# First sublayer's full modulated activations: producer moved from GpSimd to ScalarE, with new semaphore counts for the right-hand sums and an earlier Silu table preload

A Trainium2 kernel in raw Bass, reviewed for correctness before it was run.

## The reference

~~~python
import math
import jax, jax.numpy as jnp
from jax import lax
import numpy as np
D_MODEL = 1024
BATCH = 1
SEQ = 512
DEPTH = 2
N_MIXERS = 2
D_FF = 2816
EPS = 1e-6
A_HEADS = 4
A_DK = 128
A_DV = 256
A_QK = A_HEADS * A_DK
A_V = A_HEADS * A_DV
A_CONV = 4
A_CHUNK = 64
A_PROJ = 2 * A_QK + 2 * A_V + 2 * A_HEADS
B_HEADS = 4
B_DH = 128
B_DV = 2 * B_DH
B_QK = B_HEADS * 2 * B_DH
B_V = B_HEADS * B_DV
B_PROJ = 2 * B_QK + B_V
ROPE_THETA = 500000.0
ROPE_DIM = B_DH // 4
Q_BLOCK = 128
N_A = (DEPTH + 1) // 2
N_B = DEPTH // 2
kernel_name = "hybrid_mlstm_diffattn_macaron_adaln"
def rmsnorm(x, g):
    x32 = x.astype(jnp.float32)
    y = x32 * lax.rsqrt(jnp.mean(x32 * x32, -1, keepdims=True) + EPS)
    return (y * g.astype(jnp.float32)).astype(x.dtype)
def modulate(x, g, shift, scale):
    return rmsnorm(x, g) * (1.0 + scale[:, None, :]) + shift[:, None, :]
def swiglu(h, w13, w2):
    gate, up = jnp.split(h @ w13, 2, axis=-1)
    return (jax.nn.silu(gate) * up) @ w2
def rope_partial(x, cos, sin):
    half = ROPE_DIM // 2
    c = cos[:, :, None, None, :]
    s = sin[:, :, None, None, :]
    x1 = x[..., :half]
    x2 = x[..., half:ROPE_DIM]
    return jnp.concatenate([x1 * c - x2 * s, x2 * c + x1 * s, x[..., ROPE_DIM:]], axis=-1)
def mlstm_cell(q, k, v, log_i, log_f):
    nb, H, S, dk = q.shape
    dv = v.shape[-1]
    L = A_CHUNK
    nc = S // L
    def to_chunks(t):
        return jnp.moveaxis(t.reshape(nb, H, nc, L, *t.shape[3:]), 2, 0)
    xs = tuple(to_chunks(t) for t in (q, k, v, log_i, log_f))
    causal = jnp.tril(jnp.ones((L, L), dtype=bool))
    def step(carry, inp):
        C, n, m = carry
        qc, kc, vc, ic, fc = inp
        b = jnp.cumsum(fc, axis=-1)
        a = b + m[..., None]
        dlog = jnp.where(causal, b[..., :, None] - b[..., None, :] + ic[..., None, :], -jnp.inf)
        m_t = jnp.maximum(a, dlog.max(-1))
        dw = jnp.exp(dlog - m_t[..., None])
        inter = jnp.exp(a - m_t)
        s = jnp.einsum('bhtd,bhsd->bhts', qc, kc) * dw
        num = inter[..., None] * jnp.einsum('bhtd,bhvd->bhtv', qc, C) + jnp.einsum('bhts,bhsv->bhtv', s, vc)
        den = inter * jnp.einsum('bhtd,bhd->bht', qc, n) + s.sum(-1)
        h = num / jnp.maximum(jnp.abs(den), jnp.exp(-m_t))[..., None]
        b_last = b[..., -1]
        wlog = b_last[..., None] - b + ic
        m_new = jnp.maximum(b_last + m, wlog.max(-1))
        decay = jnp.exp(b_last + m - m_new)
        w = jnp.exp(wlog - m_new[..., None])
        C_new = decay[..., None, None] * C + jnp.einsum('bhs,bhsv,bhsd->bhvd', w, vc, kc)
        n_new = decay[..., None] * n + jnp.einsum('bhs,bhsd->bhd', w, kc)
        return (C_new, n_new, m_new), h
    init = (jnp.zeros((nb, H, dv, dk), jnp.float32),
            jnp.zeros((nb, H, dk), jnp.float32),
            jnp.zeros((nb, H), jnp.float32))
    _, hs = lax.scan(step, init, xs)
    return jnp.moveaxis(hs, 0, 2).reshape(nb, H, S, dv)
def mlstm_mixer(h, w_in, conv_w, conv_b, b_if, norm_g, w_out):
    nb, S, _ = h.shape
    p = h @ w_in
    qk, v, o, gates = jnp.split(p, [2 * A_QK, 2 * A_QK + A_V, 2 * A_QK + 2 * A_V], axis=-1)
    qk = lax.conv_general_dilated(qk, conv_w[:, None, :], window_strides=(1,),
                                  padding=[(A_CONV - 1, 0)],
                                  dimension_numbers=('NWC', 'WIO', 'NWC'),
                                  feature_group_count=2 * A_QK) + conv_b
    qk = jax.nn.silu(qk)
    q, k = jnp.split(qk, 2, axis=-1)
    def heads(t, d):
        return t.reshape(nb, S, A_HEADS, d).transpose(0, 2, 1, 3).astype(jnp.float32)
    q = heads(q, A_DK)
    k = heads(k, A_DK) * (A_DK ** -0.5)
    v = heads(v, A_DV)
    gates = (gates + b_if).astype(jnp.float32).transpose(0, 2, 1)
    log_i = gates[:, :A_HEADS]
    log_f = jax.nn.log_sigmoid(gates[:, A_HEADS:])
    hh = mlstm_cell(q, k, v, log_i, log_f).transpose(0, 2, 1, 3)
    hh = hh * lax.rsqrt(jnp.mean(hh * hh, -1, keepdims=True) + EPS)
    hh = hh.reshape(nb, S, A_V) * norm_g.astype(jnp.float32)
    y = (jax.nn.sigmoid(o.astype(jnp.float32)) * hh).astype(h.dtype)
    return y @ w_out
def diff_attn_mixer(h, cos, sin, w_in, lam, norm_g, w_out, lam_init):
    nb, S, _ = h.shape
    p = h @ w_in
    q, k, v = jnp.split(p, [B_QK, 2 * B_QK], axis=-1)
    q = rope_partial(q.reshape(nb, S, B_HEADS, 2, B_DH).astype(jnp.float32), cos, sin) * (B_DH ** -0.5)
    k = rope_partial(k.reshape(nb, S, B_HEADS, 2, B_DH).astype(jnp.float32), cos, sin)
    v = v.reshape(nb, S, B_HEADS, B_DV).astype(jnp.float32).transpose(0, 2, 1, 3)
    lf = lam.astype(jnp.float32)
    lam_full = jnp.exp(jnp.sum(lf[0] * lf[1])) - jnp.exp(jnp.sum(lf[2] * lf[3])) + lam_init
    q = q.transpose(0, 2, 3, 1, 4)
    k = k.transpose(0, 2, 3, 1, 4)
    n_blk = S // Q_BLOCK
    qb = jnp.moveaxis(q.reshape(nb, B_HEADS, 2, n_blk, Q_BLOCK, B_DH), 3, 0)
    k_idx = jnp.arange(S)
    def block(args):
        qblk, bi = args
        q_idx = bi * Q_BLOCK + jnp.arange(Q_BLOCK)
        s = jnp.einsum('bhcqd,bhckd->bhcqk', qblk, k)
        s = jnp.where(k_idx[None, :] <= q_idx[:, None], s, -jnp.inf)
        pr = jax.nn.softmax(s, axis=-1)
        a = pr[:, :, 0] - lam_full * pr[:, :, 1]
        return jnp.einsum('bhqk,bhkd->bhqd', a, v)
    o = lax.map(block, (qb, jnp.arange(n_blk)))
    o = jnp.moveaxis(o, 0, 2).reshape(nb, B_HEADS, S, B_DV).transpose(0, 2, 1, 3)
    o = o * lax.rsqrt(jnp.mean(o * o, -1, keepdims=True) + EPS) * norm_g.astype(jnp.float32) * (1.0 - lam_init)
    return o.reshape(nb, S, B_V).astype(h.dtype) @ w_out
def setup_inputs(seed: int = 0) -> dict:
    key = jax.random.key(seed)
    ks = jax.random.split(key, 24)
    f32 = jnp.float32
    def nrm(k, shape, scale):
        return jax.random.normal(k, shape, f32) * scale
    x = nrm(ks[0], (BATCH, SEQ, D_MODEL), 1.0)
    c = nrm(ks[1], (BATCH, D_MODEL), 1.0)
    offs = jax.random.randint(ks[2], (BATCH, 1), 0, 1024, dtype=jnp.int32)
    positions = (offs + jnp.arange(SEQ, dtype=jnp.int32)[None, :]).astype(jnp.int32)
    ada_w = nrm(ks[3], (DEPTH, D_MODEL, 9 * D_MODEL), 0.3 * D_MODEL ** -0.5)
    ada_base = jnp.zeros((DEPTH, 3, 3, D_MODEL), f32).at[:, :, 2, :].set(1.0)
    ada_b = (ada_base + nrm(ks[4], (DEPTH, 3, 3, D_MODEL), 0.02)).reshape(DEPTH, 9 * D_MODEL)
    norm_g = 1.0 + nrm(ks[5], (DEPTH, 3, D_MODEL), 0.02)
    ffn_w13 = nrm(ks[6], (DEPTH, 2, D_MODEL, 2 * D_FF), D_MODEL ** -0.5)
    ffn_w2 = nrm(ks[7], (DEPTH, 2, D_FF, D_MODEL), D_FF ** -0.5)
    a_w_in = nrm(ks[8], (N_A, D_MODEL, A_PROJ), D_MODEL ** -0.5)
    a_conv_w = nrm(ks[9], (N_A, A_CONV, 2 * A_QK), A_CONV ** -0.5)
    a_conv_b = nrm(ks[10], (N_A, 2 * A_QK), 0.02)
    i_bias = nrm(ks[11], (N_A, A_HEADS), 0.1)
    f_bias = jnp.linspace(3.0, 6.0, A_HEADS, dtype=f32)[None, :] + nrm(ks[12], (N_A, A_HEADS), 0.1)
    a_b_if = jnp.concatenate([i_bias, f_bias], axis=-1)
    a_norm_g = 1.0 + nrm(ks[13], (N_A, A_V), 0.02)
    a_w_out = nrm(ks[14], (N_A, A_V, D_MODEL), A_V ** -0.5)
    b_w_in = nrm(ks[15], (N_B, D_MODEL, B_PROJ), D_MODEL ** -0.5)
    b_lam = nrm(ks[16], (N_B, 4, B_DH), 0.1)
    b_norm_g = 1.0 + nrm(ks[17], (N_B, B_DV), 0.02)
    b_w_out = nrm(ks[18], (N_B, B_V, D_MODEL), B_V ** -0.5)
    final_g = 1.0 + nrm(ks[19], (D_MODEL,), 0.02)
    return {"x": x, "c": c, "positions": positions, "ada_w": ada_w, "ada_b": ada_b,
            "norm_g": norm_g, "ffn_w13": ffn_w13, "ffn_w2": ffn_w2,
            "a_w_in": a_w_in, "a_conv_w": a_conv_w, "a_conv_b": a_conv_b, "a_b_if": a_b_if,
            "a_norm_g": a_norm_g, "a_w_out": a_w_out,
            "b_w_in": b_w_in, "b_lam": b_lam, "b_norm_g": b_norm_g, "b_w_out": b_w_out,
            "final_g": final_g}
def reference(x, c, positions, ada_w, ada_b, norm_g, ffn_w13, ffn_w2,
              a_w_in, a_conv_w, a_conv_b, a_b_if, a_norm_g, a_w_out,
              b_w_in, b_lam, b_norm_g, b_w_out, final_g):
    inv_freq = ROPE_THETA ** (-jnp.arange(0, ROPE_DIM, 2, dtype=jnp.float32) / ROPE_DIM)
    ang = positions.astype(jnp.float32)[..., None] * inv_freq
    cos, sin = jnp.cos(ang), jnp.sin(ang)
    cond = jax.nn.silu(c)
    for i in range(DEPTH):
        ada = (cond @ ada_w[i] + ada_b[i]).reshape(-1, 3, 3, D_MODEL)
        h = modulate(x, norm_g[i, 0], ada[:, 0, 0], ada[:, 0, 1])
        x = x + 0.5 * ada[:, 0, 2, None, :] * swiglu(h, ffn_w13[i, 0], ffn_w2[i, 0])
        h = modulate(x, norm_g[i, 1], ada[:, 1, 0], ada[:, 1, 1])
        j = i // N_MIXERS
        if i % N_MIXERS == 0:
            y = mlstm_mixer(h, a_w_in[j], a_conv_w[j], a_conv_b[j], a_b_if[j], a_norm_g[j], a_w_out[j])
        else:
            lam_init = 0.8 - 0.6 * math.exp(-0.3 * i)
            y = diff_attn_mixer(h, cos, sin, b_w_in[j], b_lam[j], b_norm_g[j], b_w_out[j], lam_init)
        x = x + ada[:, 1, 2, None, :] * y
        h = modulate(x, norm_g[i, 2], ada[:, 2, 0], ada[:, 2, 1])
        x = x + 0.5 * ada[:, 2, 2, None, :] * swiglu(h, ffn_w13[i, 1], ffn_w2[i, 1])
    return rmsnorm(x, final_g)
_drawn_inputs = setup_inputs
def setup_inputs(seed=0):
    import zlib
    import numpy as np
    out = dict(_drawn_inputs(seed))
    spreads = {}
    factors = {'a_conv_b': 8.0, 'a_norm_g': 12.773, 'b_norm_g': 23.937, 'final_g': 7.907}
    for name, (base, spread) in spreads.items():
        noise = np.random.default_rng([zlib.crc32(name.encode()), seed]).standard_normal(out[name].shape)
        drawn = base * np.exp(spread * noise) if base else spread * noise
        out[name] = __import__('jax').numpy.asarray(drawn.astype(out[name].dtype))
    for name, factor in factors.items():
        out[name] = (out[name] * factor).astype(out[name].dtype)
    return out
~~~

## The kernel before

This version passed the check below.

Parts that the change does not touch are left out, as marked.

~~~python
import math
from contextlib import ExitStack
import numpy as np
import concourse.bass as bass
from concourse import mybir
F32 = mybir.dt.float32
F32R = mybir.dt.float32r
I32 = mybir.dt.int32
ALU = mybir.AluOpType
ACT = mybir.ActivationFunctionType
AX = mybir.AxisListType
P = 128
D = 1024
S = 512
FF = 2816
KT = D // P
FT = FF // P
ST = S // P
HEADS = 4
DK = 128
DV = 256
TAPS = 4
EPS = 1e-6
LAYERS = 2
SUBS = 3 * LAYERS
ROPE_DIM = DK // 4
HALF = ROPE_DIM // 2
ROPE_THETA = 500000.0
LAM_INIT = 0.8 - 0.6 * math.exp(-0.3 * 1)
MASKED = -1e30
SLOTS = 4
RAWS = 2
# ... lines 33 to 36 left out
UNITS_A = 8 + 1 + 8 + 8 + 8
UNITS_B = 16 + 8 + 8
PLAIN = (8, 4, 4, 4)
FAST = tuple(FT - n for n in PLAIN)
FAST_SLOTS = 4
UNITS = tuple(2 * n + FAST_SLOTS * m + NW2 for n, m in zip(PLAIN, FAST))
U_F0 = 0
U_A = U_F0 + UNITS[0]
U_F1 = U_A + UNITS_A
U_F2 = U_F1 + UNITS[1]
U_B = U_F2 + UNITS[2]
U_F3 = U_B + UNITS_B
U_FFN = (U_F0, U_F1, U_F2, U_F3)
U_FAST = tuple(u + 2 * n for u, n in zip(U_FFN, PLAIN))
W_FFN = tuple(u + FAST_SLOTS * m for u, m in zip(U_FAST, FAST))
FAST_BEFORE = tuple(sum(FAST[:p]) for p in range(4))
HALF_BEFORE = tuple(n // 2 for n in FAST_BEFORE)
# ... lines 54 to 58 left out
T_A = more_uses(T_F0, *[PLAIN[0] // 2] * 4)
T_A_OUT = more_uses(T_A, 8, 8, 8, 8)
T_F1 = more_uses(T_A_OUT, 2, 2, 3, 3)
T_F2 = more_uses(T_F1, *[PLAIN[1] // 2] * 4)
T_B = more_uses(T_F2, *[PLAIN[2] // 2] * 4)
T_B_OUT = more_uses(T_B, 10, 10, 18, 18)
T_F3 = more_uses(T_B_OUT, 2, 2, 3, 3)
T_FFN = (T_F0, T_F1, T_F2, T_F3)
O_F0 = (0, 0)
O_A = more_uses(O_F0, 5, 4)
O_A_OUT = more_uses(O_A, HEADS, HEADS)
O_F1 = more_uses(O_A_OUT, 1, 1)
O_F2 = more_uses(O_F1, 5, 4)
O_B = more_uses(O_F2, 5, 4)
O_B_OUT = more_uses(O_B, 2 * HEADS, 2 * HEADS)
O_F3 = more_uses(O_B_OUT, 1, 1)
O_FFN = (O_F0, O_F1, O_F2, O_F3)
N_FFN = (0, 2, 3, 5)
SQUARES = (KT + 1, KT + 4, KT + 1, KT + 1, KT + 4, KT + 1)
SQ_BASE = tuple(sum(SQUARES[:r]) for r in range(SUBS))
ADD_BASE = tuple(SQ_BASE[r] + r for r in range(SUBS))
Q_F0 = 0
Q_A = Q_F0 + KT
Q_A_OUT = Q_A + 2 * KT
Q_F1 = Q_A_OUT + KT
Q_F2 = Q_F1 + 2 * KT
Q_B = Q_F2 + 2 * KT
Q_B_OUT = Q_B + 2 * KT
Q_F3 = Q_B_OUT + KT
Q_RESULT = Q_F3 + 2 * KT
Q_IN = (Q_F0, Q_A, Q_F1, Q_F2, Q_B, Q_F3, Q_RESULT)
HALVES = tuple(SQ_BASE[r] - KT * r for r in range(SUBS))
QK_TILE = tuple(8 * (r % 4 // 2) + 2 * (r // 4) + r % 2 for r in range(16))
H2 = S // 2
LATE_MIXER = (2, 3, 5, 6)
SLICES = 9 * LAYERS
EARLY = 2
POOL_SHIFTS = (4, 5, 6, 7)
PLAIN_SLICES = (2, 3)
LATE_SLICES = ((4, 9), (9, 14), (14, 18))
MOST = 5
COLS = {}
# ... lines 101 to 105 left out
N_COLS = _n
TWO_PI = 2.0 * math.pi
# ... lines 108 to 115 left out
def build_trunk(nc, x_rows, c_row, cols, gate_bias, rope_rows, positions, ada, w13, w2, wa, wb, out):
    ctx = ExitStack()
    with ctx:
        def sem(name):
            return ctx.enter_context(nc.semaphore(name))
# ... lines 121 to 200 left out
        x_copy = nc.dram_tensor("x_copy", (P, KT, S), F32, kind="Internal").ap()
# ... lines 202 to 207 left out
        row_copy = nc.dram_tensor("row_copy", (2, HEADS, S), F32, kind="Internal").ap()
        WT_OFF = (0, 512, 896, 1152)
# ... lines 210 to 224 left out
        acc = ctx.enter_context(nc.psum_tensor("acc", [P, 4, S], F32))
        outp = ctx.enter_context(nc.psum_tensor("outp", [P, 2, S], F32))
        stats = ctx.enter_context(nc.psum_tensor("stats", [P, 2, S], F32))
# ... lines 228 to 342 left out
        OPENING, EVEN = (0, 0, 2, 5, 8), (0, 2, 4, 6, 8)
# ... lines 344 to 386 left out
        def _(sp):
            def load_unit(u, src, n=1024, after=None):
# ... lines 389 to 392 left out
                if base in (4, 5):
                    sp.wait_ge(lo_ready, base - 4 + 1)
                elif after is not None:
                    sp.wait_ge(lo_ready, after)
                elif base > 5:
                    sp.wait_ge(lo_ready, base + more - RAWS + 1)
                sp.dma_start(raw[base % RAWS][:, 0:n], src).then_inc(raw_loaded[base % RAWS], 16)
            def load_ada(sl, k):
# ... lines 401 to 413 left out
            def ffn_fast(p):
                B, W, n = U_FAST[p], W_FFN[p], N_FFN[p]
                def store_x(half):
                    if p:
                        sp.wait_ge(src_ready, Q_IN[n] + KT * (half + 1))
                    else:
                        sp.wait_ge(x_kept_dve, 4)
                        sp.wait_ge(x_kept_act, 4)
                    sp.dma_start(x_copy[:, :, tok(half)], x[:, :, tok(half)]).then_inc(x_stored, 16)
                def load_pair(j):
                    for part, buffer in enumerate(fast_raw(j)):
                        if j == 0:
                            sp.wait_ge(lo_ready, B - (B - 1 - buffer) % RAWS)
                        elif j == 1:
                            sp.wait_ge(t_lo_ready, 4 * (p + 1))
                        else:
                            sp.wait_ge(lo_ready, B + FAST_SLOTS * (j - 2) + 3)
                        sp.dma_start(raw[buffer], w13[p * N13 + 2 * (PLAIN[p] + j) + part])\
                          .then_inc(raw_loaded[buffer], 16)
# ... lines 433 to 500 left out
            for half in range(2):
                for k, n in ((0, 4), (4, 2), (6, 2)):
                    sp.wait_ge(src_ready, Q_IN[SUBS] + 8 * half + k + n)
                    sp.dma_start(out[k:k + n, :, tok(half)].rearrange("k p s -> p k s"),
                                 x[:, k:k + n, tok(half)]).then_inc(stored, 16)
            sp.wait_ge(stored, 16 * 6)
        @block.gpsimd
        def _(pool):
            pool.memset(ident[:, :], 0.0).then_inc(pool_step, 1)
            pool.memset(mask_st[:, :], 0.0).then_inc(pool_step, 1)
            pool.memset(mask_ts[:, :], 0.0).then_inc(pool_step, 1)
            pool.memset(ones[:, :], 1.0).then_inc(pool_consts, 1)
            pool.memset(eps[:, :], EPS).then_inc(pool_consts, 1)
            pool.wait_ge(pool_step, 3)
            pool.affine_select(out=ident[:, :], in_=ident[:, :], compare_op=ALU.not_equal, fill=1.0,
                               base=0, pattern=[[-1, P]], channel_multiplier=1).then_inc(pool_consts, 1)
            pool.affine_select(out=mask_st[:, :], in_=mask_st[:, :], compare_op=ALU.is_ge, fill=MASKED,
                               base=0, pattern=[[1, P]], channel_multiplier=-1).then_inc(pool_consts, 1)
            pool.affine_select(out=mask_ts[:, :], in_=mask_ts[:, :], compare_op=ALU.is_ge, fill=MASKED,
                               base=0, pattern=[[-1, P]], channel_multiplier=1).then_inc(pool_consts, 1)
            def first_low(u):
                pool.wait_ge(hi_ready, u + 1)
                src = raw[u] if u < 2 else early_raw[u - 2]
                pool.tensor_tensor(w_lo[u][:, :], src[:, :], w_hi[u][:, :].bitcast(F32), ALU.subtract)\
                    .then_inc(lo_ready, 1)
            for u in range(4):
                first_low(u)
            pool.wait_ge(cond_ready, 2)
            for k in POOL_SHIFTS:
                pool.wait_ge(early_loaded[k], 16)
                pool.tensor_tensor(early_ada[:, k, 0, :], early_ada[:, k, 0, :], cond[:, :], ALU.mult)\
                    .then_inc(shift_product, 1)
            def whole(p, k):
                pool.wait_ge(act_lo_ready, Q_IN[N_FFN[p]] + (2 * KT if p else KT))
                pool.tensor_tensor(mod[:, k, :], h_hi[:, k, :].bitcast(F32), h_lo[:, k, :].bitcast(F32), ALU.add)\
                    .then_inc(whole_ready, 1)
            pool.wait_ge(lo_ready, 6)
            for k in range(KT):
                whole(0, k)
            for p in range(1, 4):
                for k in range(KT // 2, KT):
                    whole(p, k)
        @block.tensor
        def _(pe):
            def three(bank, a_hi, a_lo, b_hi, b_lo, start, stop, onto=False):
                pe.matmul(bank, a_hi, b_hi, start=start, stop=False, skip_group_check=onto)
                pe.matmul(bank, a_hi, b_lo, start=False, stop=False, skip_group_check=onto)
                return pe.matmul(bank, a_lo, b_hi, start=False, stop=stop, skip_group_check=onto)
            def block_of(s, n):
                return w_hi[s][:, n * P:(n + 1) * P], w_lo[s][:, n * P:(n + 1) * P]
            def take_acc(T, n):
                if T[n % 4] + n // 4:
                    pe.wait_ge(acc_free[n % 4], T[n % 4] + n // 4)
            def unit(base, more, bank):
                pe.wait_ge(lo_ready, base + more + 1)
                for k in range(KT):
                    last = three(bank, *block_of(base % SLOTS, k), h_hi[:, k, :], h_lo[:, k, :],
                                 k == 0, k == KT - 1)
                last.then_inc(unit_done, 1)
            def first_group(U, T, n):
                def product(s, k, half):
                    t = tok(half)
                    last = three(acc[:, s, t], *block_of((U + s) % SLOTS, k),
                                 h_hi[:, k, t], h_lo[:, k, t], k == 0, k == KT - 1)
                    if half == 1 and k == KT - 1:
                        last.then_inc(unit_done, 1)
                for half in range(2):
                    together = 3 if half else 2
                    side_by_side = KT - 2 if half else KT
                    for k in range(side_by_side):
                        pe.wait_ge(act_lo_ready, Q_IN[n] + 8 * half + k + 1)
                        for s in range(together):
                            if half == 0 and k == 0:
                                pe.wait_ge(lo_ready, U + s + 1)
                                take_acc(T, s)
                            product(s, k, half)
                    for s in range(together):
                        for k in range(side_by_side, KT):
                            pe.wait_ge(act_lo_ready, Q_IN[n] + 8 * half + k + 1)
                            product(s, k, half)
                    for s in range(together, 4):
                        if half == 0:
                            pe.wait_ge(lo_ready, U + s + 1)
                            take_acc(T, s)
                        for k in range(KT):
                            product(s, k, half)
                            if half == 0 and n and s == 2 and k == 3:
                                norm_sum(n, 1)
            def out_product(U, T, q, s, k, early=()):
                pe.wait_ge(act_lo_ready, q + k + 1)
                if k == 0:
                    pe.wait_ge(lo_ready, U + s + 1)
                    take_acc(T, s)
                y = early[k] if k < len(early) else (h_hi[:, k, :], h_lo[:, k, :])
# ... lines 595 to 603 left out
            def v_half(U, T, first):
                for m in range(4):
                    u = U + m
                    s = u % SLOTS
                    pe.wait_ge(lo_ready, u + 1)
                    for tt in range(ST):
                        if m == 0:
                            take_acc(T, first + tt)
                        for k in (2 * m, 2 * m + 1):
                            last = v_product(acc[:, tt, :], tt, k, s)
                        if m == 3 and tt < ST - 1:
                            last.then_inc(v_tile_done, 1)
                    last.then_inc(unit_done, 1)
# ... lines 617 to 625 left out
            def opening_group():
                def product(s, k):
                    if k == 0:
                        pe.wait_ge(lo_ready, s + 1)
                        pe.wait_ge(x_kept_act, s + 1)
                    pe.wait_ge(act_lo_ready, k + 1)
                    last = three(acc[:, s, :], *block_of(s, k), h_hi[:, k, :], h_lo[:, k, :], k == 0, k == KT - 1)
                    if k == KT - 1:
# ... lines 634 to 655 left out
            def seven_products(p, j, more=0):
                B, F, T = U_FAST[p] + FAST_SLOTS * j, FAST_BEFORE[p], T_FFN[p]
                gate, up = fast_banks(j)
                first = 3 * (F + j) + 3 * more
                def lows(n):
                    pe.wait_ge(lo_ready, B + n + 1 + FAST_SLOTS * more)
                def term(bank, n, part, hi, lo, start):
                    s = (B + n) % SLOTS
# ... lines 664 to 698 left out
            def ffn(p):
                U, T, W = U_FFN[p], T_FFN[p], W_FFN[p]
# ... lines 701 to 713 left out
                def out_tile(j, bank, t, use, more=0, hold=False, between=lambda m: None):
                    pe.wait_ge(out_free[bank], O_FFN[p][bank] + 1 + use + more)
                    for m in range(4):
                        base = W + 4 * j + m
                        pe.wait_ge(lo_ready, base + 1 + 8 * more)
                        pe.wait_ge(g_lo_ready, FT * p + W2_START[m] + W2_SPLIT[m])
                        for b in range(W2_SPLIT[m]):
# ... lines 721 to 741 left out
            def out_projection(U, T, O, n, early=()):
                for half in range(2):
                    t = tok(half)
                    for s in range(4, 8):
# ... lines 746 to 748 left out
                        else:
                            take_acc(T, s + 4 * half)
                            bank = acc[:, s % 4, t]
                        pe.wait_ge(lo_ready, U + s + 1)
                        for k in range(KT):
                            if half and s == 4 and k == 5:
# ... lines 755 to 758 left out
            def mixer_a():
                U, T = U_A, T_A
# ... lines 761 to 856 left out
            def mixer_b():
                U, T = U_B, T_B
                first_group(U, T, 4)
                v_half(U + 4, T, 4)
                def chunk(c):
# ... lines 862 to 866 left out
                    for k in range(KT):
                        u = U + 20 + k // 2
                        pe.wait_ge(lo_ready, u + 1)
                        last = v_product(bank, c - 12, k, u % SLOTS)
                        if c == 15 and k % 2:
# ... lines 872 to 972 left out
        def _(act):
            def high_part(base, more=0, n=1024):
# ... lines 975 to 982 left out
                act.activation(w_hi[base % SLOTS][:, 0:n], src[:, 0:n], ACT.Copy).then_inc(hi_ready, 1)
            def split_high(q, k, t=slice(0, S), bias=None, dst=None):
                act.wait_ge(src_ready, q + 1)
                if bias is None:
# ... lines 987 to 1016 left out
            def gate_of(p, f):
                u, j, F = U_FFN[p] + 2 * f, f % 2, FT * p + f
                act.wait_ge(unit_done, u + 1)
                if F >= 2:
                    act.wait_ge(g_lo_ready, F - 1)
                act.activation(buf[j][:, :], acc[:, 2 * j, :], ACT.Silu).then_inc(acc_free[2 * j], 1)
            def product_high(p, f):
                j = f % 2
                act.wait_ge(acc_free[2 * j + 1], T_FFN[p][2 * j + 1] + f // 2 + 1)
                act.activation(g_hi[:, f, :], buf[j][:, :], ACT.Copy).then_inc(g_hi_ready, 1)
            def fast_pairs(p):
                B, W, F, c = U_FAST[p], W_FFN[p], FAST_BEFORE[p], PLAIN[p] - 4
                def full_modulated(ks):
                    for k in ks:
                        act.wait_ge(act_lo_ready, Q_IN[N_FFN[p]] + KT + k + 1)
                        act.activation(mod[:, k, :], mod[:, k, :], ACT.Identity,
                                       bias=ada_v[:, 3 * N_FFN[p], k:k + 1]).then_inc(full_ready, 1)
                def right_high(i):
                    t = (T1, T3, T2, T4)[i]
# ... lines 1036 to 1065 left out
                U = U_FFN[p] + 2 * c
# ... lines 1067 to 1100 left out
                if p == 1:
                    act.wait_ge(c_loaded, 32)
                    act.activation(cond[:, :], cond[:, :], ACT.Silu).then_inc(cond_ready, 1)
                fast_gate(FAST[p] - 1)
                high_part(W + 3, 0, W2_SPLIT[3] * P)
# ... lines 1106 to 1151 left out
            def mixer_a():
                U, T = U_A, T_A
                for t in range(8):
                    high_part(U + t + 4)
                    read_out(act, T, t)
                    act.activation(a_qk[:, t, :], buf[t % 2][:, :], ACT.Silu).then_inc(a_qk_ready, 1)
                high_part(U + 12)
                act.wait_ge(lam_sum_kept, 1)
# ... lines 1160 to 1162 left out
                act.wait_ge(act_step, 1)
                act.activation(rows[:, 6, :], rows[:, 5, :], ACT.Ln, bias=1.0).then_inc(f_log_ready, 1)
                def o_gate(t):
                    act.wait_ge(unit_done, U + 17 + t + 1)
                    act.activation(a_o[:, t, :], stat[:, :], ACT.Tanh, scale=0.5).then_inc(a_o_ready, 1)
                def decays(h):
                    act.wait_ge(diag_ready, h + 1)
# ... lines 1170 to 1245 left out
            def mixer_b():
                U, T = U_B, T_B
# ... lines 1248 to 1270 left out
                def exps(n):
# ... lines 1272 to 1276 left out
                    for c in range(2):
                        act.activation(b_p[n % 2][:, c, 0:(i + 1) * P], acc[:, 2 + c, 0:(i + 1) * P], ACT.Exp,
                                       bias=neg_max[:, n % 2, c:c + 1], accum_out=row_sum[:, n % 2, c:c + 1])\
                           .then_inc(acc_free[2 + c], 1)
                def keep_turned(n):
# ... lines 1282 to 1292 left out
                def head_root(h):
                    act.wait_ge(b_ss_done, h + 1)
                    if h < 2:
                        act.activation(b_qk[:, 9 + 2 * h, :], stat[:, :], ACT.Sqrt, bias=eps[:, 0:1], scale=1.0 / DV)\
                           .then_inc(b_std_ready, 1)
                        return
                    cs = slice(ST * h, ST * h + ST)
                    act.activation(head_std[:, cs], stat[:, cs], ACT.Sqrt, bias=eps[:, 0:1], scale=1.0 / DV)\
                       .then_inc(b_std_ready, 1)
                def keep_factor(h):
# ... lines 1303 to 1329 left out
                        keep_factor(2)
                        head_square(3)
                    if k == 4:
                        head_root(3)
                    if k == 5:
                        keep_factor(3)
                return out_projection(U + 24, T_B_OUT, O_B_OUT, 4)
            act.dma_start(cond[:, :], c_row.broadcast_to([P, D])).then_inc(c_loaded, 16)
            act.dma_start(gbias[:, :], gate_bias).then_inc(small_loaded, 16)
            act.dma_start(rope_row[:, :], rope_rows).then_inc(small_loaded, 16)
            act.preload_act_table(ACT.Silu)
            act.wait_ge(c_loaded, 16)
            act.activation(cond_bank, cond[:, :], ACT.Silu).then_inc(cond_ready, 1)
            act.activation(cond[:, :], cond[:, :], ACT.Silu).then_inc(cond_ready, 1)
            act.preload_act_table(ACT.Sqrt)
            act.wait_ge(pool_consts, 5)
            for j in range(ST):
                act.wait_ge(x_tok_loaded[j // 2], 16)
                act.activation(h_lo[:, 2 * j:2 * j + 2, :].rearrange("p a s -> p (a s)"), x_tok[:, j, :],
                               ACT.Square, accum_out=tok_sum[:, j:j + 1])\
                   .then_inc(x_tok_summed, 1)
            act.wait_ge(x_tok_summed, ST)
            act.activation(std_col[:, :], tok_sum[:, :], ACT.Sqrt, bias=eps[:, 0:1], scale=1.0 / D)\
               .then_inc(std_ready, 2)
            def keep_x(k):
                act.wait_ge(x_turned, k + 1)
                act.activation(x[:, k, :], acc[:, k % 4, :], ACT.Copy).then_inc(x_kept_act, 1)
            def scale_column(k):
                act.wait_ge(scale_summed, k + 1)
                act.activation(scale_col[:, k:k + 1], early_sum[:, 1, k:k + 1], ACT.Identity,
                               scale=col[:, COLS["norm_g"] + k:COLS["norm_g"] + k + 1],
                               bias=gate_col[:, k:k + 1]).then_inc(scale_made, 1)
            def shift_column(k):
                if k in POOL_SHIFTS:
                    n = POOL_SHIFTS.index(k) + 1
                    act.wait_ge(shift_product, n)
                    act.activation(early_ada[:, k, 0, :], early_ada[:, k, 0, :], ACT.Copy,
                                   accum_out=early_sum[:, 0, k:k + 1]).then_inc(pool_shift_summed, 1)
                    act.wait_ge(pool_shift_summed, n)
                else:
                    act.wait_ge(shift_summed, k + 1 - sum(n < k for n in POOL_SHIFTS))
                act.activation(ada_v[:, 0, k:k + 1], early_sum[:, 0, k:k + 1], ACT.Identity,
                               bias=col[:, COLS["ada_b"] + k:COLS["ada_b"] + k + 1]).then_inc(shift_made, 1)
            def first_split(k):
                act.wait_ge(src_ready, k + 1)
                act.wait_ge(shift_made, k + 1)
                act.activation(h_hi[:, k, :], stat[:, :], ACT.Identity, bias=ada_v[:, 0, k:k + 1])\
                   .then_inc(act_hi_ready, 1)
            high_part(0)
            keep_x(4)
            keep_x(5)
            act.wait_ge(col_loaded, 16)
            act.wait_ge(early_bias, 1)
            scale_column(0)
            high_part(1)
            shift_column(0)
            first_split(0)
            keep_x(6)
            keep_x(7)
            high_part(2)
            for k in range(1, KT):
                scale_column(k)
                shift_column(k)
                first_split(k)
                if k == 1:
                    high_part(3)
            norm(1, U_A, ffn(0))
            norm(2, U_F1, mixer_a(), mixer=True)
            norm(3, U_F2, ffn(1))
            norm(4, U_B, ffn(2))
            norm(5, U_F3, mixer_b(), mixer=True)
            last_square = ffn(3)
            root(SUBS, 0)
# ... lines 1403 to 1405 left out
        def _(dve):
# ... lines 1407 to 1413 left out
            def low_part(base, more=0, n=1024):
                dve.wait_ge(hi_ready, base + more + 1)
                s = base % SLOTS
                dve.tensor_tensor(w_lo[s][:, 0:n], raw[base % RAWS][:, 0:n],
                                  w_hi[s][:, 0:n].bitcast(F32), ALU.subtract).then_inc(lo_ready, 1)
            def lows(q, bias, make, t=slice(0, S)):
                def low(k):
                    dve.wait_ge(act_hi_ready, q + k + 1)
                    hi = h_hi[:, k, t].bitcast(F32)
                    if bias is None:
                        ins = dve.tensor_tensor(h_lo[:, k, t], buf[k % 2][:, t], hi, ALU.subtract)
                    else:
                        ins = dve.scalar_tensor_tensor(out=h_lo[:, k, t], in0=modulated_home(q, k)[:, t],
                                                       scalar=bias[:, k:k + 1], in1=hi,
                                                       op0=ALU.add, op1=ALU.subtract)
                    ins.then_inc(act_lo_ready, 1)
                for k in range(KT + 1):
                    if k < KT:
                        if k >= homes(q):
                            dve.wait_ge(act_lo_ready, q + k - homes(q) + 1)
                        make(k)
                    if k >= 1:
# ... lines 1436 to 1439 left out
            def norm(n, U, update=None, add=None, mixer=False):
                dve.wait_ge(ada_ready, 3 * n + 2 - EARLY)
                dve.scalar_tensor_tensor(out=scale_col[:, :], in0=ada_v[:, 3 * n + 1, :], scalar=1.0,
                                         in1=colv("norm_g", n * KT, KT), op0=ALU.add, op1=ALU.mult)\
                   .then_inc(scale_ready, 1)
# ... lines 1445 to 1473 left out
                dve.wait_ge(scale_ready, n)
                lows(Q_IN[n], ada_v[:, 3 * n, :], lambda k: modulated(k, 0), tok(0))
                low_part(U + 2)
                if mixer:
# ... lines 1478 to 1482 left out
                inverse_rms(n, 1)
                lows(Q_IN[n] + KT, ada_v[:, 3 * n, :], lambda k: modulated(k, 1), tok(1))
            def prepare_residual(r, factor):
                dve.wait_ge(ada_ready, 3 * r + 3 - EARLY)
                dve.tensor_scalar(gate_col[:, :], ada_v[:, 3 * r + 2, :], factor, None, ALU.mult)\
                   .then_inc(gate_ready, 1)
                dve.memset(sumsq[:, :], 0.0).then_inc(sq_added, 1)
# ... lines 1490 to 1507 left out
            def ada_bias(sl):
                dve.tensor_tensor(ada_v[:, sl, :], ada_sum[:, :], colv("ada_b", sl * KT, KT), ALU.add)\
                   .then_inc(ada_ready, 1)
            def ada_one(sl, k):
                a = ada_place(sl, k)
                dve.wait_ge(ada_loaded[a % 4], 16 * (a // 4 + 1))
                if k == 0 and sl > EARLY:
                    dve.wait_ge(ada_ready, sl - EARLY)
                ada_tile(ada_buffer(a), cond[:, :], ada_sum[:, k:k + 1], ada_used)
# ... lines 1517 to 1523 left out
            def late_biases(p):
                first, last = LATE_SLICES[p]
                n = last - first
                dve.wait_ge(ada_used, (last - EARLY) * KT)
                dve.wait_ge(ada_ready, first - EARLY)
                dve.tensor_tensor(ada_v[:, first:last, :], late_sum[:, 0:n, :],
                                  colv("ada_b", first * KT, n * KT).rearrange("p (a k) -> p a k", k=KT), ALU.add)\
                   .then_inc(ada_ready, n)
            def product(p, f):
                j, F = f % 2, FT * p + f
                dve.wait_ge(unit_done, U_FFN[p] + 2 * f + 2)
                dve.wait_ge(acc_free[2 * j], T_FFN[p][2 * j] + f // 2 + 1)
                dve.tensor_tensor(buf[j][:, :], buf[j][:, :], acc[:, 2 * j + 1, :], ALU.mult)\
                   .then_inc(acc_free[2 * j + 1], 1)
            def product_low(p, f):
                dve.wait_ge(g_hi_ready, FT * p + f + 1)
                dve.tensor_tensor(g_lo[:, f, :], buf[f % 2][:, :], g_hi[:, f, :].bitcast(F32), ALU.subtract)\
                   .then_inc(g_lo_ready, 1)
            def fast_pairs(p):
                B, W, F, c = U_FAST[p], W_FFN[p], FAST_BEFORE[p], PLAIN[p] - 4
                U = U_FFN[p] + 2 * c
                def right_sum_of(i):
                    b11, b12, b22, b21 = (right_sum(t) for t in (T1, T3, T2, T4))
                    dst, one, other, op = ((b11, b11, b12, ALU.subtract), (b12, b22, b12, ALU.subtract),
                                           (b22, b22, b11, ALU.add), (b21, b22, b21, ALU.subtract))[i]
                    if p:
                        dve.wait_ge(full_ready, KT // 2 * p)
                    if i or p == 0:
                        dve.wait_ge(whole_ready, KT // 2 * (p + (2 if i else 1)))
                    if i:
                        dve.wait_ge(t_summed, 4 * p + i)
                    dve.tensor_tensor(dst, one, other, op).then_inc(t_summed, 1)
                def right_low(i):
                    t = (T1, T3, T2, T4)[i]
                    dve.wait_ge(t_hi_ready, 4 * p + i + 1)
                    hi = t_hi[t][:, :, :].bitcast(F32)
                    if t == T2:
                        ins = dve.scalar_tensor_tensor(out=t_lo[t][:, :, :], in0=right_sum(t), scalar=-1.0, in1=hi,
                                                       op0=ALU.mult, op1=ALU.subtract)
                    else:
                        ins = dve.tensor_tensor(t_lo[t][:, :, :], right_sum(t), hi, ALU.subtract)
                    ins.then_inc(t_lo_ready, 1)
                def left_sum(j, n):
                    if j == FAST[p]:
                        return
                    gate, up = fast_raw(j)
                    done = 3 * (F + j)
                    if n == 0:
                        for part, buffer in enumerate((gate, up)):
                            count = loads(B + (B - buffer) % RAWS) if buffer < RAWS else HALF_BEFORE[p] + 1
                            count += j // 2
                            dve.wait_ge(raw_loaded[buffer], 16 * count)
                        if j:
                            dve.wait_ge(lo_ready, B + FAST_SLOTS * (j - 1) + 3)
                        else:
                            dve.wait_ge(t_lo_ready, 4 * (p + 1))
# ... lines 1580 to 1582 left out
                    else:
                        dve.wait_ge(sums_ready, done + n)
                        if n == 2 and j:
                            dve.wait_ge(lo_ready, B + FAST_SLOTS * j)
                        a, b = ((8, 2 * gate), (10, 2 * gate + 1))[n - 1]
                        dve.tensor_tensor(arena[:, 9 + n, :], arena[:, a, :], arena[:, b, :], ALU.add)\
                           .then_inc(sums_ready, 1)
                def factor_low(j, n):
# ... lines 1591 to 1595 left out
                    dve.tensor_tensor(slot(w_lo[s], n), two_factors(j, n), slot(w_hi[s], n).bitcast(F32), ALU.subtract)\
                       .then_inc(lo_ready, 1)
                def fast_product(j):
                    dve.wait_ge(unit_done, B + FAST_SLOTS * j + 3)
# ... lines 1600 to 1648 left out
            def ffn(p):
# ... lines 1650 to 1666 left out
                W = W_FFN[p]
# ... lines 1668 to 1730 left out
            def mixer_a():
                U, T = U_A, T_A
# ... lines 1733 to 1750 left out
                R = [rows[:, n, :] for n in range(8)]
# ... lines 1752 to 1770 left out
                dve.wait_ge(u_turned, 1)
                dve.tensor_copy(u_col[:, :], stat[:, 0:ST * HEADS]).then_inc(u_col_ready, 1)
                def diagonal(h):
                    dve.wait_ge(neg_m_loaded, 16)
# ... lines 1775 to 1863 left out
                def make(t):
                    h = t // 2
                    if t >= 2:
                        dve.wait_ge(act_lo_ready, Q_A_OUT + t - 1)
                    dve.wait_ge(a_factor_ready, h + 1)
                    dve.wait_ge(gated_ready, t + 1)
# ... lines 1870 to 1872 left out
                def low(t):
                    lo, hi = (y_lo[t][:, :], y_hi[t][:, :]) if t < 2 else (h_lo[:, t, :], h_hi[:, t, :])
                    dve.wait_ge(act_hi_ready, Q_A_OUT + t + 1)
                    dve.tensor_tensor(lo, buf[t % 2][:, :], hi.bitcast(F32), ALU.subtract)\
                       .then_inc(act_lo_ready, 1)
                divisor(3)
                make(0)
# ... lines 1880 to 1908 left out
            def trig_reduce(step):
                A, B = trig_a[:, :], trig_b[:, :]
# ... lines 1911 to 1923 left out
            def mixer_b():
                U, T = U_B, T_B
# ... lines 1926 to 1950 left out
                def combine(n):
                    h, i = divmod(n, ST)
                    N = (i + 1) * P
# ... lines 1954 to 1982 left out
                def make(t):
                    h = t // 2
                    if t >= 2:
                        dve.wait_ge(act_lo_ready, Q_B_OUT + t - 1)
                    dve.wait_ge(b_factor_ready, h + 1)
                    dve.scalar_tensor_tensor(out=buf[t % 2][:, :], in0=b_o[:, t, :],
                                             scalar=bg_col[:, t % 2:t % 2 + 1], in1=b_qk[:, 9 + 2 * h, :],
                                             op0=ALU.mult, op1=ALU.mult).then_inc(src_ready, 1)
                def low(t):
                    dve.wait_ge(act_hi_ready, Q_B_OUT + t + 1)
                    dve.tensor_tensor(h_lo[:, t, :], buf[t % 2][:, :], h_hi[:, t, :].bitcast(F32), ALU.subtract)\
                       .then_inc(act_lo_ready, 1)
                for t in range(4):
                    low_part(U + t + 4)
# ... lines 1997 to 1999 left out
                for n in range(4 * HEADS):
# ... lines 2001 to 2013 left out
                    if n == 11:
                        low_part(U + 12 + n)
                    if n < 12 and n not in (6, 10):
                        rope(4 + n)
                    if n < 11:
# ... lines 2019 to 2058 left out
                dve.tensor_copy(x[:, k, :], acc[:, k, :]).then_inc(x_kept_dve, 1)
            dve.wait_ge(pool_consts, 5)
            dve.wait_ge(std_ready, 2)
            link(dve.reciprocal(inv_col[:, :], std_col[:, :]))
            dve.tensor_tensor(rstd[:, :].rearrange("p (j k) -> p j k", k=P),
                              ident[:, :].unsqueeze(1).broadcast_to([P, ST, P]),
                              inv_col[:, :].unsqueeze(2).broadcast_to([P, ST, P]), ALU.mult)\
               .then_inc(rstd_ready, 2)
            dve.wait_ge(x_kept_dve, 4)
            dve.wait_ge(cond_ready, 1)
            def first_scale(k):
                dve.wait_ge(early_loaded[k], 16)
                ada_tile(early_ada[:, k, 1, :], cond_bank, early_sum[:, 1, k:k + 1], scale_summed)
            def first_shift(k):
                if k not in POOL_SHIFTS:
                    ada_tile(early_ada[:, k, 0, :], cond_bank, early_sum[:, 0, k:k + 1], shift_summed)
            def first_modulated(k):
                dve.wait_ge(scale_made, k + 1)
                if k == 0:
                    dve.wait_ge(rstd_spread, 2)
                if k >= 4:
                    dve.wait_ge(x_kept_act, k - 3)
                if k:
                    dve.wait_ge(act_lo_ready, k)
                dve.scalar_tensor_tensor(out=stat[:, :], in0=x[:, k, :], scalar=scale_col[:, k:k + 1],
                                         in1=aux[:, :], op0=ALU.mult, op1=ALU.mult).then_inc(src_ready, 1)
            def first_low(k):
                dve.wait_ge(act_hi_ready, k + 1)
                dve.scalar_tensor_tensor(out=h_lo[:, k, :], in0=stat[:, :], scalar=ada_v[:, 0, k:k + 1],
                                         in1=h_hi[:, k, :].bitcast(F32), op0=ALU.add, op1=ALU.subtract)\
                   .then_inc(act_lo_ready, 1)
            first_scale(0)
            first_shift(0)
            first_modulated(0)
            first_low(0)
            first_scale(1)
            first_shift(1)
            for k in range(1, KT):
                first_modulated(k)
                if k + 1 < KT:
                    first_scale(k + 1)
                first_low(k)
                if k + 1 < KT:
                    first_shift(k + 1)
            for j in range(2):
                dve.memset(outp[:, j, 0:1], 0.0).then_inc(out_free[j], 1)
            norm(1, U_A, *ffn(0))
            norm(2, U_F1, *mixer_a(), mixer=True)
            norm(3, U_F2, *ffn(1))
# ... lines 2108 to 2127 left out
def kernel(**inputs):
# ... lines 2129 to 2161 left out
    aps = [nc.dram_tensor(k, v.shape, mybir.dt.from_np(v.dtype), kind="ExternalInput").ap()
           for k, v in arrays.items()]
    out = nc.dram_tensor("out", (KT, P, S), F32, kind="ExternalOutput").ap()
# ... lines 2165 to 2168 left out
~~~

## The change

The fast feed-forward products need the whole-precision modulated activations in `mod`. For the first sublayer GpSimd rebuilt them late, as `h_hi + h_lo`. The new version has ScalarE write `mod[:, k, :]` straight from `stat` plus the shift, right after it makes `h_hi`, and counts this on `full_ready`. GpSimd keeps only the upper-half tiles of the three later feed-forwards, the right-hand sums wait on the new counts, and the Silu table is preloaded once the opening Sqrt is done.

~~~diff
--- before.py
+++ after.py
@@ -530,14 +530,11 @@
                 pool.wait_ge(early_loaded[k], 16)
                 pool.tensor_tensor(early_ada[:, k, 0, :], early_ada[:, k, 0, :], cond[:, :], ALU.mult)\
                     .then_inc(shift_product, 1)
             def whole(p, k):
-                pool.wait_ge(act_lo_ready, Q_IN[N_FFN[p]] + (2 * KT if p else KT))
+                pool.wait_ge(act_lo_ready, Q_IN[N_FFN[p]] + 2 * KT)
                 pool.tensor_tensor(mod[:, k, :], h_hi[:, k, :].bitcast(F32), h_lo[:, k, :].bitcast(F32), ALU.add)\
                     .then_inc(whole_ready, 1)
-            pool.wait_ge(lo_ready, 6)
-            for k in range(KT):
-                whole(0, k)
             for p in range(1, 4):
                 for k in range(KT // 2, KT):
                     whole(p, k)
         @block.tensor
@@ -1350,8 +1347,9 @@
                    .then_inc(x_tok_summed, 1)
             act.wait_ge(x_tok_summed, ST)
             act.activation(std_col[:, :], tok_sum[:, :], ACT.Sqrt, bias=eps[:, 0:1], scale=1.0 / D)\
                .then_inc(std_ready, 2)
+            act.preload_act_table(ACT.Silu)
             def keep_x(k):
                 act.wait_ge(x_turned, k + 1)
                 act.activation(x[:, k, :], acc[:, k % 4, :], ACT.Copy).then_inc(x_kept_act, 1)
             def scale_column(k):
@@ -1374,8 +1372,10 @@
                 act.wait_ge(src_ready, k + 1)
                 act.wait_ge(shift_made, k + 1)
                 act.activation(h_hi[:, k, :], stat[:, :], ACT.Identity, bias=ada_v[:, 0, k:k + 1])\
                    .then_inc(act_hi_ready, 1)
+                act.activation(mod[:, k, :], stat[:, :], ACT.Identity, bias=ada_v[:, 0, k:k + 1])\
+                   .then_inc(full_ready, 1)
             high_part(0)
             keep_x(4)
             keep_x(5)
             act.wait_ge(col_loaded, 16)
@@ -1545,12 +1545,11 @@
                 def right_sum_of(i):
                     b11, b12, b22, b21 = (right_sum(t) for t in (T1, T3, T2, T4))
                     dst, one, other, op = ((b11, b11, b12, ALU.subtract), (b12, b22, b12, ALU.subtract),
                                            (b22, b22, b11, ALU.add), (b21, b22, b21, ALU.subtract))[i]
-                    if p:
-                        dve.wait_ge(full_ready, KT // 2 * p)
-                    if i or p == 0:
-                        dve.wait_ge(whole_ready, KT // 2 * (p + (2 if i else 1)))
+                    dve.wait_ge(full_ready, KT + KT // 2 * p)
+                    if i and p:
+                        dve.wait_ge(whole_ready, KT // 2 * p)
                     if i:
                         dve.wait_ge(t_summed, 4 * p + i)
                     dve.tensor_tensor(dst, one, other, op).then_inc(t_summed, 1)
                 def right_low(i):
@@ -2079,8 +2078,9 @@
                 if k >= 4:
                     dve.wait_ge(x_kept_act, k - 3)
                 if k:
                     dve.wait_ge(act_lo_ready, k)
+                    dve.wait_ge(full_ready, k)
                 dve.scalar_tensor_tensor(out=stat[:, :], in0=x[:, k, :], scalar=scale_col[:, k:k + 1],
                                          in1=aux[:, :], op0=ALU.mult, op1=ALU.mult).then_inc(src_ready, 1)
             def first_low(k):
                 dve.wait_ge(act_hi_ready, k + 1)
~~~

## The check

The check is the build for the chip, then a run in the instruction-level simulator with its race detector on. The run must end, and the outputs must be finite and agree with the reference within bounds. The ways it can end:

A. it passes
B. a data race: two accesses to the same memory (SBUF, PSUM or DRAM) that nothing orders, a PSUM bank conflict among them
C. a semaphore race: a wait that different increments can meet, or an increment or clear that is not ordered with a wait and can change what the wait sees
D. deadlock or hang: instructions wait on each other for ever, whether the build finds the cycle, the simulator stops, or the run times out
E. NaN or inf turns up in an output or on the way
F. wrong values: finite, but they differ from the reference by more than the check allows
G. a read of memory that was never written or still holds another tile's data, or an access out of bounds
H. the build refuses the kernel: no space, an operand or instruction that the hardware rules do not allow, or a check of the builder such as low-precision accumulation
I. the chip stops the program with an error

## The review, before the run

**`stat`, the riskiest place.** `stat` lies in PSUM: elsewhere a transposed result (`u_turned`) and a matmul unit (`unit_done`) are read from it. The first norm passes every k through this one bank.
- DVE `first_modulated(k)` writes `stat`.
- ACT reads it for `h_hi` and increments `act_hi_ready`.
- ACT now reads it a second time for `mod` and increments `full_ready`.
- DVE `first_low(k)` reads `in0=stat[:, :]` after only `dve.wait_ge(act_hi_ready, k + 1)`.

Before the change, `act_hi_ready` meant ACT had left the bank. Now it fires between two ACT reads, so nothing orders ACT's second read against `first_low(k)`. Both cover all 128 partitions and 512 columns of the same bank.

The Trainium skill's PSUM page says two different engines may not access one bank × quadrant at once. It counts ScalarE read against VectorE read as a collision that returns wrong data.

The overlap is real in time. For k = 0, DVE runs `first_modulated(0)` then `first_low(0)` with nothing between. DVE is released just as ACT starts a 512-element activation, about 0.4 to 0.6 µs. For k = 7 there is no `first_scale(8)` either. For k = 1 to 6, `first_scale(k + 1)` may hide the overlap, but only by luck.

The new `dve.wait_ge(full_ready, k)` sits in `first_modulated`. It protects the next write of `stat`, not this read. A wait for `full_ready >= k + 1` in `first_low` would close the gap.

**Overwrite of `stat`.** `first_modulated(k)` waits `act_lo_ready >= k` and `full_ready >= k`. Both readers of tile k-1 are then done. Safe.

**`full_ready` counts.** Eight increments come from `first_split`. `full_modulated` then gives four for each p >= 1, as the old wait `KT // 2 * p` implies. The new wait `KT + KT // 2 * p` asks 8, 12, 16, 20, which matches. ACT is the only visible producer.

**`whole_ready` counts.** GpSimd now gives four for each of p = 1, 2, 3. The wait `KT // 2 * p` asks 4, 8, 12 for i > 0. For p = 0 all of `mod` comes from ACT, and the `full_ready` wait of 8 precedes every sum. Safe.

**Deadlock.** `first_split(0)` needs only `src_ready` and `shift_made`, and both activations then finish without DVE. `keep_x(6)` and `keep_x(7)` follow before any `first_modulated(k >= 4)` needs them. No cycle found.

**Memory behind `mod`.** Writes move from after `act_lo_ready >= 8` and `lo_ready >= 6` into the opening, while `early_ada` and `early_raw` are live. The allocation is left out.
- `load_pair(1)` and `left_sum(0, 0)` wait for `t_lo_ready`, which suggests `mod` shares space with the later arena buffers.
- If `x_tok` sits there in the same order, `mod[:, 0, :]` covers features 0 to 511 of token block 0. `keep_x(5)` has already waited for six turned tiles.
- Tiles 1 to 7 come after `keep_x(7)`, so that overlap would be safe.
- An overlap with `early_raw` or `early_ada` would race. No visible line shows one, and `early_raw` is named apart from `raw[2]` and `raw[3]`.

**GpSimd.** Dropping its p = 0 work also drops its reads of `h_hi` and `h_lo`, so no hazard is added. The simplified wait `Q_IN[N_FFN[p]] + 2 * KT` equals the old one for p >= 1.

**Numerics and tables.** `stat + shift` in fp32 is what `h_hi + h_lo` approximates. Copy and Identity follow the Silu preload, and the opening's only Sqrt work precedes it. Operand shapes match the `h_hi` activation beside it.

**Least trust:** ACT's second read of `stat` beside `first_low`. The remaining doubt is whether the detector counts two reads of one bank.

A 0.37, B 0.50, C 0.02, D 0.03, E 0.01, F 0.03, G 0.02, H 0.01, I 0.01

Forecast: B

## The result

The version failed with a data race.

~~~text
PsumBankConflict: PSUM bank conflict (core 0): DVE READ(stats) and the earlier Activation READ(stats) both use PSUM bank 6, partitions 0-31, and nothing orders them: the earlier instruction is Activation instruction #18 and engine DVE is only synchronized with Activation instructions through #17. Two engines may not access one 2048-byte PSUM bank within the same 32-partition quadrant at the same time, reads included and whether or not their bytes overlap (here partitions 0-127 on Activation and 0-127 on DVE): the bank is one single-ported RAM per partition and the hardware does not arbitrate. On trn2 the NEFF runs to completion and NRT reports TRAINIUM_NC_ERROR_TYPE_PSUM_COLLISION (NRT_EXEC_COMPLETED_WITH_ERR, code 1004), a colliding read can return corrupted data and a colliding Activation or DVE write is mostly dropped; measured for every pairing of a PE write, an Activation read or write and a DVE read or write in one block, clean across quadrants and across banks. Order the two with a semaphore wait, or put them on different banks. (neuron-cc's scheduler fences such pairs, in a pass concourse does not run; Tile serializes the accesses to each PSUM bank.)
Prior Instruction I-8674 : ACT Activation out=[dt.float32@mod_53_set:[[4096, 128], [1, 512]]] in=[dt.float32@stats_set:[[1024, 128], [1, 512]], dt.float32@ada_v_74_set:[[144, 128], [1, 1]], 1, 0] func=ActivationFunctionType.Identity  update:S[full_ready]++1
Current Instruction I-12086 : DVE TensorScalarPtr wait:S[act_hi_ready]>=1 out=[dt.float32r@h_lo_51_set:[[4096, 128], [1, 512]]] in=[dt.float32@stats_set:[[1024, 128], [1, 512]], dt.float32@ada_v_74_set:[[144, 128], [1, 1]], dt.float32@h_hi_50_set:[[4096, 128], [1, 512]]] op0=AluOpType.add reverse0=False op1=AluOpType.subtract reverse1=False apply_transpose=False is_tensor_scalar_addr=False is_scalar_tensor_tensor=True is_tensor_tensor_scan=False negate_second_output=False  update:S[act_lo_ready]++1
~~~

## The repair

A later version passed the same check. Against the failing version:

~~~diff
--- before.py
+++ after.py
@@ -1365,22 +1365,22 @@
                                    accum_out=early_sum[:, 0, k:k + 1]).then_inc(pool_shift_summed, 1)
                     act.wait_ge(pool_shift_summed, n)
                 else:
                     act.wait_ge(shift_summed, k + 1 - sum(n < k for n in POOL_SHIFTS))
                 act.activation(ada_v[:, 0, k:k + 1], early_sum[:, 0, k:k + 1], ACT.Identity,
                                bias=col[:, COLS["ada_b"] + k:COLS["ada_b"] + k + 1]).then_inc(shift_made, 1)
             def first_split(k):
                 act.wait_ge(src_ready, k + 1)
                 act.wait_ge(shift_made, k + 1)
-                act.activation(h_hi[:, k, :], stat[:, :], ACT.Identity, bias=ada_v[:, 0, k:k + 1])\
-                   .then_inc(act_hi_ready, 1)
                 act.activation(mod[:, k, :], stat[:, :], ACT.Identity, bias=ada_v[:, 0, k:k + 1])\
                    .then_inc(full_ready, 1)
+                act.wait_ge(full_ready, k + 1)
+                act.activation(h_hi[:, k, :], mod[:, k, :], ACT.Copy).then_inc(act_hi_ready, 1)
             high_part(0)
             keep_x(4)
             keep_x(5)
             act.wait_ge(col_loaded, 16)
             act.wait_ge(early_bias, 1)
             scale_column(0)
             high_part(1)
             shift_column(0)
             first_split(0)
@@ -2072,26 +2072,24 @@
                 if k not in POOL_SHIFTS:
                     ada_tile(early_ada[:, k, 0, :], cond_bank, early_sum[:, 0, k:k + 1], shift_summed)
             def first_modulated(k):
                 dve.wait_ge(scale_made, k + 1)
                 if k == 0:
                     dve.wait_ge(rstd_spread, 2)
                 if k >= 4:
                     dve.wait_ge(x_kept_act, k - 3)
                 if k:
-                    dve.wait_ge(act_lo_ready, k)
                     dve.wait_ge(full_ready, k)
                 dve.scalar_tensor_tensor(out=stat[:, :], in0=x[:, k, :], scalar=scale_col[:, k:k + 1],
                                          in1=aux[:, :], op0=ALU.mult, op1=ALU.mult).then_inc(src_ready, 1)
             def first_low(k):
                 dve.wait_ge(act_hi_ready, k + 1)
-                dve.scalar_tensor_tensor(out=h_lo[:, k, :], in0=stat[:, :], scalar=ada_v[:, 0, k:k + 1],
-                                         in1=h_hi[:, k, :].bitcast(F32), op0=ALU.add, op1=ALU.subtract)\
+                dve.tensor_tensor(h_lo[:, k, :], mod[:, k, :], h_hi[:, k, :].bitcast(F32), ALU.subtract)\
                    .then_inc(act_lo_ready, 1)
             first_scale(0)
             first_shift(0)
             first_modulated(0)
             first_low(0)
             first_scale(1)
             first_shift(1)
             for k in range(1, KT):
                 first_modulated(k)
~~~

## Which parts matter

Each of these was run through the same check:

- only the part of the repair at lines 1374 to 1378 (from `act.activation(h_hi[:, k, :], stat[:, :], ACT.Identity, bias=ada_v[:, `) of the failing version: passed the check
- only the part of the repair at lines 2081 to 2081 (from `dve.wait_ge(act_lo_ready, k)`) of the failing version: failed with a data race, as before
- only the part of the repair at lines 2087 to 2088 (from `dve.scalar_tensor_tensor(out=h_lo[:, k, :], in0=stat[:, :], scalar=ada`) of the failing version: failed with a data race ("RaceCondition: Single-core race (core 0) / READ(mod_53) without proper synchronization with prior op WRITE(mod_53) which is Activation instruction #18, but this READ is only synchronized with Activation instructions through #17. / Prior Instruction I-8674 : ACT Activation out=[dt.float32@mod_53_set:[[4096, 128], [1, 512]]] in=[dt.float32@stats_set:[[1024, 128], [1, 512]], dt.float32@ada_v_74_set:[[144, 128], [1, 1]], 1, 0] func=ActivationFunctionType.Identity  update:S[full_ready]++1")

## Why

**The fault.** The change added a second ScalarE read of `stat` to `first_split(k)`, placed after the read that sends the signal:

- `act.activation(h_hi[:, k, :], stat[:, :], ...)` with `.then_inc(act_hi_ready, 1)`
- `act.activation(mod[:, k, :], stat[:, :], ...)` with `.then_inc(full_ready, 1)`

On VectorE, `first_low(k)` reads `in0=stat[:, :]` after `dve.wait_ge(act_hi_ready, k + 1)` and nothing else. Before the change that count meant ScalarE had finished with `stat` for trip k. Now it arrives with one ScalarE read still to come.

**How the message arises.** VectorE waits with `wait:S[act_hi_ready]>=1`. Since the wait is `k + 1`, this is k = 0.

The increment that meets it belongs to the `h_hi` activation, so VectorE is "only synchronized with Activation instructions through #17". The next ScalarE instruction in `first_split(0)` is the `mod` activation. That is #18, the one with `update:S[full_ready]++1`.

The `acc` and `outp` tensors declare six banks of 512 fp32, and `stats` comes next, which agrees with bank 6. Both instructions read 512 columns on partitions 0-127. Two engines therefore use one bank with no order between them.

The added `dve.wait_ge(full_ready, k)` stands in `first_modulated(k)`. It guards the next write of `stat`, one trip later, and is skipped for k = 0.

**The repair.** The part in `first_split` passed by itself, so it decides. It does three things:

- The `mod` activation comes first and becomes the only read of `stat` in `first_split`.
- ScalarE then waits `act.wait_ge(full_ready, k + 1)`.
- `h_hi` is copied from `mod`, and in `first_split` only that copy raises `act_hi_ready`.

When VectorE passes its unchanged wait, ScalarE's read of `stat` has completed. The wait on `full_ready` also orders ScalarE's own read of `mod` after its write. This is a cure: the order now really exists, and the signal again means what its reader takes it to mean.

**The other parts.**

- Dropping `dve.wait_ge(act_lo_ready, k)` alone failed as before. It removes a wait and adds no order.
- Making `first_low` read `mod` instead of `stat` alone only moved the race. `first_low` leaves the bank, but it now reads what #18 writes. The tool reports "READ(mod_53) without proper synchronization" against the same instruction and the same limit, #17.

In the full repair these two parts take `first_low`'s read off PSUM and drop one of the waits before `stat` is written again. The check does not need them.

The rest of the original change is the GpSimd counts, the waits in `right_sum_of`, the Silu preload and the earlier writes of `mod`. All of it is present in the run that passed with the `first_split` part alone, so the check finds no fault there.

A smaller repair would be `dve.wait_ge(full_ready, k + 1)` in `first_low`, with everything else as it was (not run).

**Not settled.** The tool output shows one conflict, on trip 0. The code has the same shape on trips 1 to 7, but no message shows them. Whether the failing version's numbers would have been right is not shown.

## On a chip

It would very likely do harm on a chip: the Trainium skill's PSUM page reports ScalarE-read against VectorE-read on one bank and quadrant raising `PSUM_COLLISION`, ending with status 1004, and mostly returning wrong data to the colliding readers, so both `mod` and `h_lo` could be corrupted. By the code, VectorE is released by the completion of the `h_hi` activation, just as ScalarE is free to begin the `mod` read, so an overlap on trip 0 is probable. No run on a chip is shown.

## The review in hindsight

The review was right, and chose the right letter. The deciding step was to ask what the old signal now proves: "Before the change, `act_hi_ready` meant ACT had left the bank. Now it fires between two ACT reads". It then saw that the added `full_ready` wait "protects the next write of `stat`, not this read", so the change's own guard did not mislead it. It named k = 0, the trip the tool reported.

There is one real flaw. It kept 0.37 on a pass because of "whether the detector counts two reads of one bank". The hardware rule it had just cited counts reads against reads, and the tool message says "reads included".

Its remark that `first_scale(k + 1)` may hide the overlap on trips 1 to 6 concerns timing on a chip. The tool's complaint is that "nothing orders them", and on those trips nothing in the code does either.

The open question about memory behind `mod` was fairly marked as resting on omitted lines. The run with the `first_split` part alone still writes `mod` in the opening, and it passed.

## What to carry to other kernels

When a second read of a shared buffer is added after an instruction that signals completion, look up every waiter on that signal: it no longer means the engine has finished with the buffer. On PSUM, treat two reads by different engines of one bank and quadrant as a conflict that needs a semaphore between them. A wait before the next write of a buffer does not order the reads of the current trip. Pointing the waiter at the newly written copy does not help unless its wait also covers that write; here doing so only turned a bank conflict into a race on `mod`.
